# A change to a kernel

A Trainium2 kernel in Tile. Each change is traced through the code before it is run; then its result is given, and at the end why.

## The inputs

From the reference program:

~~~python
D_MODEL = 2048
BATCH = 1
SEQ = 512
DEPTH = 1
HEAD_DIM = 128
N_HEADS = D_MODEL // HEAD_DIM
N_HEADS_A = N_HEADS // 2
N_HEADS_B = N_HEADS - N_HEADS_A
WIDTH_A = N_HEADS_A * HEAD_DIM
WIDTH_B = N_HEADS_B * HEAD_DIM
DIL_CONFIGS = ((128, 1), (512, 4), (2048, 16))
DIL_BLOCK = 128
NSA_KV_GROUPS = 2
NSA_HPG = N_HEADS_B // NSA_KV_GROUPS
KV_WIDTH_B = NSA_KV_GROUPS * HEAD_DIM
CMP_BLOCK = 32
CMP_STRIDE = 16
CMP_HIDDEN = 2 * HEAD_DIM
SEL_BLOCK = 64
SEL_TOP_N = 16
SEL_FORCED_LOCAL = 2
SEL_Q_CHUNK = 64
FORCE_BONUS = 1.0e3
WIN_SIZE = 512
WIN_BLOCK = 128
N_GATES = 3
FFN_HIDDEN = -(-(8 * D_MODEL) // (3 * 256)) * 256
RMS_EPS = 1e-6
NEG_INF = -1e30
COL_SIZES = (WIDTH_A, WIDTH_A, WIDTH_A,
             WIDTH_B,
             KV_WIDTH_B, KV_WIDTH_B,
             KV_WIDTH_B, KV_WIDTH_B,
             KV_WIDTH_B, KV_WIDTH_B,
             N_HEADS_B * N_GATES)
P_IN = sum(COL_SIZES)
kernel_name = "hybrid_dilated_nsa_swiglu_block"
def setup_inputs(seed: int = 0) -> dict:
    key = jax.random.key(seed)
    ks = jax.random.split(key, 20)
    f32 = jnp.float32
    nrm = lambda k, shape, fan_in: jax.random.normal(k, shape, f32) * (fan_in ** -0.5)
    gain = lambda k, shape: 1.0 + 0.02 * jax.random.normal(k, shape, f32)
    return {
        "x": jax.random.normal(ks[0], (BATCH, SEQ, D_MODEL), f32),
        "norm1_g": gain(ks[1], (DEPTH, D_MODEL)),
        "w_in": nrm(ks[2], (DEPTH, D_MODEL, P_IN), D_MODEL),
        "cmp_pe_k": 0.1 * jax.random.normal(ks[3], (DEPTH, CMP_BLOCK, HEAD_DIM), f32),
        "cmp_w1_k": nrm(ks[4], (DEPTH, CMP_BLOCK * HEAD_DIM, CMP_HIDDEN), CMP_BLOCK * HEAD_DIM),
        "cmp_w2_k": nrm(ks[5], (DEPTH, CMP_HIDDEN, HEAD_DIM), CMP_HIDDEN),
        "cmp_pe_v": 0.1 * jax.random.normal(ks[6], (DEPTH, CMP_BLOCK, HEAD_DIM), f32),
        "cmp_w1_v": nrm(ks[7], (DEPTH, CMP_BLOCK * HEAD_DIM, CMP_HIDDEN), CMP_BLOCK * HEAD_DIM),
        "cmp_w2_v": nrm(ks[8], (DEPTH, CMP_HIDDEN, HEAD_DIM), CMP_HIDDEN),
        "grp_norm_a": gain(ks[9], (DEPTH, WIDTH_A)),
        "grp_norm_b": gain(ks[10], (DEPTH, WIDTH_B)),
        "w_out": nrm(ks[11], (DEPTH, WIDTH_A + WIDTH_B, D_MODEL), WIDTH_A + WIDTH_B),
        "norm2_g": gain(ks[12], (DEPTH, D_MODEL)),
        "w_gate": nrm(ks[13], (DEPTH, D_MODEL, FFN_HIDDEN), D_MODEL),
        "w_up": nrm(ks[14], (DEPTH, D_MODEL, FFN_HIDDEN), D_MODEL),
        "w_down": nrm(ks[15], (DEPTH, FFN_HIDDEN, D_MODEL), FFN_HIDDEN),
        "final_g": gain(ks[16], (D_MODEL,)),
    }
def setup_inputs(seed=0):
    import zlib
    import numpy as np
    out = dict(_drawn_inputs(seed))
    spreads = {}
    factors = {'norm1_g': 2.71,
     'cmp_pe_k': 8.0,
     'grp_norm_a': 15.389,
     'grp_norm_b': 15.802,
     'norm2_g': 5.2,
     'final_g': 8.433,
     'cmp_pe_v': 3.109}
    for name, (base, spread) in spreads.items():
        noise = np.random.default_rng([zlib.crc32(name.encode()), seed]).standard_normal(out[name].shape)
        drawn = base * np.exp(spread * noise) if base else spread * noise
        out[name] = __import__('jax').numpy.asarray(drawn.astype(out[name].dtype))
    for name, factor in factors.items():
        out[name] = (out[name] * factor).astype(out[name].dtype)
    return out
~~~

## The kernel

This version passes the check below. Parts that the changes do not touch are left out, as marked.

~~~python
import math
from collections import deque
from contextlib import ExitStack
import numpy as np
import concourse.bass as bass
import concourse.tile as tile
from concourse import mybir
from concourse._compat import with_exitstack
F32 = mybir.dt.float32
F32R = mybir.dt.float32r
AF = mybir.ActivationFunctionType
OP = mybir.AluOpType
S = 512
D = 2048
KB = D // 128
HD = 128
NH = 8
FF = 5632
FB = FF // 128
PH = 4
PAIRS = 20
NCH = PAIRS // PH
FC = 2 * PAIRS
PASS2 = tuple(8 * b + a for a in range(8) for b in range(2))
EPS = 1e-6
BIG = 1e30
TWO = 2
AHEAD = (1, 2)
CLOSE = (1, 2, 3, 4)
OFF_QA, OFF_KA, OFF_VA, OFF_QB = 0, 1024, 2048, 3072
OFF_KC, OFF_VC, OFF_KS, OFF_VS, OFF_KW, OFF_VW, OFF_G = 4096, 4352, 4608, 4864, 5120, 5376, 5632
SM_G1, SM_G2, SM_GF, SM_GA, SM_GB, SM_PK, SM_PV = 0, 16, 32, 48, 56, 64, 96
NSM = 128
NCMP = 31
MH, ML, WH, WL = 32, 32, 16, 16
W1_AFTER = {"ks": (0, 0), "kw": (0, 3), "vs": (4, 3), "vw": (3, 3)}
def plan():
    p = [("c", u) for u in range(8)]
    n = 0
    for name in ("ks", "kw", "vs", "vw"):
        for half in range(2):
            p.append(("in", name, 0, half))
            for _ in range(W1_AFTER[name][half]):
                p.append(("w1", n))
                n += 1
    for j in range(NH):
        if j == 4:
            for name in ("ks", "kw", "vs", "vw"):
                for half in range(2):
                    p.append(("in", name, 1, half))
        for name in ("qb", "qa", "ka", "va"):
            for half in range(2):
                p.append(("in", name, j, half))
    for half in (1, 0):
        p += [("out", nb, half) for nb in (range(KB) if half else PASS2)]
    p += [("quad", f, q) for f in range(FB) for q in range(4)]
    p += [("dq", c, m, q) for c in range(NCH) for m in range(4) for q in range(4)]
    return p
IN_OFF = {"ks": OFF_KS, "kw": OFF_KW, "vs": OFF_VS, "vw": OFF_VW, "qb": OFF_QB, "qa": OFF_QA,
          "ka": OFF_KA, "va": OFF_VA}
@with_exitstack
def block_kernel(ctx: ExitStack, tc: tile.TileContext, xt, wst, wdn, smalls, wg, w2c, bias, ident_in, out):
# ... lines 63 to 66 left out
    base = ctx.enter_context(tc.tile_pool(name="base", bufs=1))
    wp = ctx.enter_context(tc.tile_pool(name="wp", bufs=1))
    ps = ctx.enter_context(tc.tile_pool(name="ps", bufs=1, space=bass.MemoryType.PSUM))
    scp = ctx.enter_context(tc.tile_pool(name="scp", bufs=1, space=bass.MemoryType.DRAM))
    def placed(pool, n, at, **kw):
        return pool.tile([128, n + 64], F32R, **kw)[:, at:at + n]
    sm = base.tile([128, NSM], F32, name="sm")
    ident = base.tile([128, 128], F32, name="ident")
    ones = base.tile([128, 128], F32, name="ones")
    slot = {x: base.tile([128, KB * S + 64], F32R, name="a" + x) for x in "hl"}
    ah = slot["h"][:, MH:MH + KB * S].rearrange("p (a b) -> p a b", b=S)
    al = slot["l"][:, ML:ML + KB * S].rearrange("p (a b) -> p a b", b=S)
    dve.memset(ones, 1.0)
    act.activation(ident[:, :1], ones[:, :1], AF.Copy)
    warm = ps.tile([128, 512], F32, tag="misc", name="warm")
    for _ in range(12):
        pe.matmul(warm[:, :128], ones, ones, start=True, stop=True)
    raws = {}
    state = {"load": 0, "split": 0}
    LA = 4
    free = {"raw": LA, "rawx": 0}
    tag_of = {}
    n_units = next(u for u, d in enumerate(units) if d[0] == "quad")
    loads = [(u, wst[u], None) for u in range(n_units)]
    for u in range(n_units, len(units), 4):
        a11, a21, a22, a12 = (wst[u + q] for q in range(4))
        loads += [((u, "A11"), a11, None), ((u, "Y"), a21, a22), ((u, "A12"), a12, None), ((u, "X"), a21, a11),
                  ((u, "A22"), a22, None)]
    loads += [(("fin", k), wdn[2 * k:2 * k + 2].rearrange("n p c -> p n c"), None) for k in range(KB // 2)]
    pools = {"raw": wp}
    def load_to(n):
        while state["load"] < min(n, len(loads)):
            tag = max(free, key=lambda t: (free[t], t))
            if not free[tag]:
                return
            free[tag] -= 1
            key, src, more = loads[state["load"]]
            t = pools[tag].tile([128, 1024], F32, tag=tag, name="raw", bufs=LA if tag == "raw" else 2)
            if key in (0, 1):
                for k in range(2):
                    c = slice(512 * k, 512 * k + 512)
                    sp.dma_start(t[:, c], src[:, c])
            elif len(src.shape) == 3:
                sp.dma_start(t.rearrange("p (n c) -> p n c", n=2), src)
            else:
                sp.dma_start(t, src)
            if more is not None:
                pool_e.dma_start(t, more, accum_op=OP.add)
            raws[key] = t
            tag_of[key] = tag
            state["load"] += 1
    def release(key):
        del raws[key]
        free[tag_of[key]] += 1
    late = {}
    lag = deque()
    ring = {}
    def wsplit(n, even):
        if n not in ring:
            ring.pop(n - 3, None)
            ring[n] = wp.tile([128, 2048 + 64], F32R, tag="w", name="w", bufs=3)
        at = MH if even else WH
        return ring[n][:, at:at + 1024], ring[n][:, at + 1024:at + 2048]
    class Job:
        def __init__(self, src, n=None, part=None, prep=None, load=None, dst=None, even=False, done=(), width=1024):
            self.src, self.n, self.part, self.prep, self.load, self.dst = src, n, part, prep, load, dst
            self.even, self.done, self.width = even, done, width
        def first(self):
            if self.load:
                self.load()
            if self.dst:
                self.h, self.l = self.dst()
            else:
                self.h, self.l = wsplit(self.n, self.even)
                if self.part is not None:
                    c = slice(512 * self.part, 512 * self.part + 512)
                    self.h, self.l = self.h[:, c], self.l[:, c]
            act.activation(self.h, self.src(), AF.Copy)
        def second(self):
            dve.tensor_tensor(self.l, self.src(), self.h.bitcast(F32), op=OP.subtract)
            for key in self.done:
                release(key)
    def half_of(u, k):
        return lambda: raws[u][:, 512 * k:512 * k + 512]
    jobs = []
    for u, d in enumerate(units[:n_units]):
        for k in range(2):
            jobs.append(Job(half_of(u, k), load=lambda u=u: load_to(u + 1), even=True, done=(u,) if k else ()))
    n_plain = len(jobs)
    k = 2 * units.index(("out", 0, 1))
    jobs[k + 1], jobs[k + 2] = jobs[k + 2], jobs[k + 1]
    for i, j in enumerate(jobs):
        j.n, j.part = i // 2, i % 2
    def split_to(n):
        while state["split"] < min(n + 1, n_plain + 1):
            i = state["split"]
            if i < n_plain:
                jobs[i].first()
            if i:
                jobs[i - 1].second()
            state["split"] += 1
    wide = {}
    turns = {}
    def mm3(o, wh, wl, mh, ml, start, stop):
        pe.matmul(o, wh, mh, start=start, stop=False)
        pe.matmul(o, wh, ml, start=False, stop=False)
        pe.matmul(o, wl, mh, start=False, stop=stop)
    pos = {"half": 0}
    side_hook = [lambda: None]
    def tick():
        i = pos["half"]
        pos["half"] += 1
        if i < n_plain:
            split_to(i + (AHEAD[i] if i < len(AHEAD) else 3))
        for f in turns.pop(i, ()):
            f()
        load_to(i // 2 + LA + (2 if i // 2 + LA + 2 > n_units else 0) if i < n_plain else len(loads))
        while lag and lag[0][0] <= i:
            lag.popleft()[1]()
        return i
    def next_half():
        i = tick()
        j = jobs[i] if i < n_plain else wide[i]
        return j.h, j.l
    def later(n, f):
        i = len(lag)
        while i and lag[i - 1][0] > pos["half"] + n:
            i -= 1
        lag.insert(i, (pos["half"] + n, f))
    def flush():
        while lag:
            lag.popleft()[1]()
    def run_unit(subs):
        for k in range(0, len(subs), 4):
            h, l = next_half()
            for s in range(4):
                o, mh, ml, st, sp_ = subs[k + s]
                mm3(o, h[:, 128 * s:128 * s + 128], l[:, 128 * s:128 * s + 128], mh, ml, st, sp_)
                if s % 2:
                    side_hook[0]()
    class Rsqrt:
        def __init__(self, cols, width, eps=None):
            nt = len(cols)
            p = ps.tile([128, 512], F32, tag="misc", name="prs")
# ... lines 211 to 213 left out
            rs = base.tile([128, 8, 8], F32, tag="rs", name="rs", bufs=2)
            self.rs = rs
            self.v, self.y, self.z = v, y, z = rs[:, 0, :nt], rs[:, 1, :nt], rs[:, 2, :nt]
            if eps is None:
                dve.tensor_scalar(v, p[:, :32 * nt:32], 1.0 / width, EPS, op0=OP.mult, op1=OP.add)
            else:
                dve.scalar_tensor_tensor(v, p[:, :32 * nt:32], 1.0 / width, eps, op0=OP.mult, op1=OP.add)
            act.activation(y, v, AF.Sqrt)
            dve.reciprocal(y, y)
            dve.scalar_tensor_tensor(z, y, -0.5, v, op0=OP.mult, op1=OP.mult)
            dve.tensor_tensor(z, z, y, op=OP.mult)
            dve.scalar_tensor_tensor(y, z, 1.5, y, op0=OP.add, op1=OP.mult)
        def invert(self):
            dve.tensor_tensor(self.z, self.v, self.y, op=OP.mult)
            dve.tensor_scalar(self.v, self.v, EPS, None, op0=OP.mult)
    class Spread:
        def __init__(self, col, on_act=False):
            self.n = col.shape[-1]
            self.r = base.tile([128, 512], F32, tag="r", name="r", bufs=2)
            for t in range(self.n):
                r = self.r[:, 128 * t:128 * t + 128]
                if on_act:
                    act.activation(r, ident, AF.Copy, scale=col[:, t:t + 1])
                else:
                    dve.tensor_scalar(r, ident, col[:, t:t + 1], None, op0=OP.mult)
        def __call__(self, copy=True, tag="misc", bufs=1):
            pb = ps.tile([128, 512], F32, tag=tag, name="prb", bufs=bufs)
            for t in range(self.n):
                c = slice(128 * t, 128 * t + 128)
                pe.matmul(pb[:, c], ones, self.r[:, c], start=True, stop=True)
            if not copy:
                return pb
            act.activation(self.r[:, :128 * self.n], pb[:, :128 * self.n], AF.Copy)
            return self.r
    def tokens(*accs):
        return [[a[:, 128 * t:128 * t + 128] for a in accs] for t in range(accs[0].shape[-1] // 128)]
    def split_act(i, src, gain):
        act.activation(ah[:, i, :], src, AF.Copy, scale=gain)
        dve.scalar_tensor_tensor(al[:, i, :], src, gain, ah[:, i, :].bitcast(F32), op0=OP.mult,
                                 op1=OP.subtract)
    attn = ExitStack()
    ap_ = attn.enter_context(tc.tile_pool(name="attn", bufs=1))
    osb = ap_.tile([128, KB, S], F32, name="osb")
    gates = ap_.tile([128, 4, 32], F32, name="gates")[:, :, :24]
    kc = ap_.tile([128, 64], F32, name="kc")
    acc = ap_.tile([128, 2, S], F32, name="acc")
    cmp_ = ExitStack()
    cp = cmp_.enter_context(tc.tile_pool(name="cmp", bufs=1))
    kvs = cp.tile([128, 2, 2, 16, 2, 2, 32], F32R, name="kvs")
    wgt = cp.tile([128, KB, 24], F32, name="wgt")
    wgs = cp.tile([128, KB, 2, 24], F32R, name="wgs")
# ... lines 265 to 268 left out
    def tmp(name="tmp"):
        return ap_.tile([128, S], F32, tag="tmp", name=name, bufs=3)
    act.dma_start(sm, smalls)
    xc = {}
    def load_x(k):
        t = tmp("xc")
        sp.dma_start(t, xt[k])
        xc[k] = t
# ... lines 277 to 279 left out
    pc = [ps.tile([128, 512], F32, tag=t, name="pc", bufs=2) for t in ("proj", "proj", "sc", "sc")]
    def square(k, x):
        t = acc[:, 0, :] if k == 0 else cp.tile([128, S], F32, tag="ku", name="xsq", bufs=2)
        act.activation(t, x, AF.Square)
        if k:
            dve.tensor_tensor(acc[:, 0, :], acc[:, 0, :], t, op=OP.add)
    for k in range(KB):
        x = xc.pop(k)
        split_act(k, x, sm[:, SM_G1 + k:SM_G1 + k + 1])
        later(0 if k < KB - 1 else -1, lambda k=k, x=x: square(k, x))
        if k + 2 < KB:
            load_x(k + 2)
# ... lines 292 to 298 left out
    dve.tensor_tensor(wgs[:, :, 1, :], wgt, wgs[:, :, 0, :].bitcast(F32), op=OP.subtract)
    split_to(pos["half"] + 4)
    r1 = Rsqrt(tokens(acc[:, 0, :]), D)
    pg = ps.tile([128, 512], F32, tag="o", name="pg")
    for k in range(KB):
        pe.matmul(pg[:48, :], wgs[:, k, :, :], ah[:, k, :], start=(k == 0), stop=False, skip_group_check=True)
        pe.matmul(pg[:24, :], wgs[:, k, 0, :], al[:, k, :], start=False, stop=(k == KB - 1), skip_group_check=True)
        if k == 11:
            r1 = Spread(r1.y)()
    tasks = deque()
    pend = []
    def kv_low():
        if pend:
            l, u, h = pend.pop()
            dve.tensor_tensor(l, u, h.bitcast(F32), op=OP.subtract)
    def kv_part(s, g, v):
        if not v:
            kv_src[0] = tmp()
            dve.tensor_tensor(kv_src[0].rearrange("p (i c) -> p c i", i=16),
# ... lines 318 to 321 left out
        u = cp.tile([128, S], F32, tag="ku", name="ku", bufs=2)
        uv = u.rearrange("p (i c) -> p i c", i=16)
        n = 32 - v
        if v:
            pool_e.memset(uv[:, :, 31:], 0.0)
        dve.tensor_tensor(uv[:, :, :n], tv[:, :, v:], sm[:, c:c + 16, None].to_broadcast([128, 16, n]), op=OP.add)
        h, l = (kvs[:, s, v, :, i, g, :] for i in range(2))
        act.activation(h, uv, AF.Copy)
        kv_low()
        pend.append((l, uv, h))
    kv_src = [None]
    for s in range(2):
        for g in range(2):
            for v in range(2):
                tasks.append(lambda s=s, g=g, v=v: kv_part(s, g, v))
    def task():
        (tasks.popleft() if tasks else kv_low)()
    side_hook[0] = task
    gated = []
    def gates_in():
        gated.append(tmp())
        dve.tensor_tensor(gated[0][:48, :], pg[:48, :], r1[:48, :], op=OP.mult)
    tasks.insert(2, gates_in)
    def gates_out():
        t = gated[0]
        p = ps.tile([128, 4, 128], F32, tag="misc", name="pgt")
        for b in range(4):
            pe.transpose(p[:, b, :48], t[:48, 128 * b:128 * b + 128], ident[:48, :48])
        act.activation(gates, p[:, :, :24], AF.Copy)
        dve.tensor_tensor(gates, gates, p[:, :, 24:48], op=OP.add)
        act.activation(gates, gates, AF.Sigmoid)
    hid = {}
    def w1_unit(n):
        s, i = divmod(n, 8)
        if n == 0:
            hid[0] = ps.tile([128, 512], F32, tag="t", name="phid", bufs=2)
            hid[1] = ps.tile([128, 512], F32, tag="t", name="phid", bufs=2)
# ... lines 359 to 370 left out
    def compressed(s):
        pt = ps.tile([128, 512], F32, tag="misc", name="phidt")
# ... lines 373 to 386 left out
        p2 = ps.tile([128, 512], F32, tag="misc", name="pcmp")
# ... lines 388 to 400 left out
    def in_unit(p, half):
        run_unit([(p, ah[:, 8 * half + k, :], al[:, 8 * half + k, :], half == 0 and k == 0,
                   half == 1 and k == 7) for k in range(8)])
    def kvq(tag):
        return ap_ if tag[1] in "sw" else late["pool"]
    def evac(p, tag, scale=None, keep=False):
        t = tmp()
        if scale is None:
            dve.tensor_tensor(t, p, r1, op=OP.mult)
        else:
            dve.scalar_tensor_tensor(t, p, scale, r1, op0=OP.mult, op1=OP.mult)
        ph, pl = (MH, ML) if tag[0] == "k" else (WH, WL)
        h = placed(kvq(tag), S, ph, tag=tag + "h", name=tag + "h")
        l = placed(kvq(tag), S, pl, tag=tag + "l", name=tag + "l")
        act.activation(h, t, AF.Copy)
        dve.tensor_tensor(l, t, h.bitcast(F32), op=OP.subtract)
        return (h, l, t) if keep else (h, l)
    def evac_v(p):
        t = tmp()
        dve.tensor_tensor(t, p, r1, op=OP.mult)
        return t
    def v_turn(t, tag):
        p = ps.tile([128, 512], F32, tag="misc", name="pv")
        for b in range(4):
            pe.transpose(p[:, 128 * b:128 * b + 128], t[:, 128 * b:128 * b + 128], ident)
        h = placed(kvq(tag), S, WH, tag=tag + "h", name=tag + "h")
        l = placed(kvq(tag), S, WL, tag=tag + "l", name=tag + "l")
        act.activation(h, p, AF.Copy)
        dve.tensor_tensor(l, p, h.bitcast(F32), op=OP.subtract)
        return (h, l)
    SCALE = -1.0 / math.sqrt(HD)
    def load_bias(i):
        b = late["pool"].tile([128, 640], F32, tag="bias", name="bias", bufs=2)
        sp.dma_start(b, bias[i])
        return b
    class Att:
        def __init__(self, kind, q, k, v, bias_t, gate, o, first, last, done=None):
            self.kind, self.q, self.k, self.v, self.bias = kind, q, k, v, bias_t
            self.gate, self.o, self.first, self.last, self.done = gate, o, first, last, done
            self.e = {}
            self.s_steps = [self.cmp_s] if kind == "cmp" else [lambda: self.s([3]), lambda: self.s([2]),
                                                               lambda: self.s([1, 0])]
            self.t_steps = [self.cmp_t, self.cmp_pv] if kind == "cmp" else [
                lambda: self.t([3]), lambda: self.t([2]), lambda: self.t([1, 0]), self.pv]
        def scale_rows(self, e, den, t, guard):
            if guard:
                dve.tensor_scalar(den, den, 1e-30, None, op0=OP.max)
            dve.reciprocal(den, den)
            if self.gate is None:
                dve.tensor_scalar(e, e, den, None, op0=OP.mult)
            else:
                dve.tensor_scalar(e, e, den, gates[:, t, self.gate:self.gate + 1], op0=OP.mult, op1=OP.mult)
        def s(self, tiles):
            p = ps.tile([128, 512], F32, tag="sc", name="psc", bufs=2)
            e = late["pool"].tile([128, 128 * sum(t + 1 for t in tiles)], F32, tag=f"e{tiles[0]}", name="e")
            st = late["pool"].tile([128, 4], F32, tag="st", name="st", bufs=4)
# ... lines 457 to 477 left out
        def t(self, tiles):
            p = ps.tile([128, 512], F32, tag="t", name="pt", bufs=2)
# ... lines 480 to 493 left out
        def pv(self):
            vh, vl = self.v()
            if self.first:
                self.o["p"] = ps.tile([128, 512], F32, tag="o", name="po")
# ... lines 498 to 507 left out
        def cmp_s(self):
            p = ps.tile([128, 512], F32, tag="sc", name="psc", bufs=2)
            e = late["pool"].tile([128, 4, 32], F32, tag="ec", name="ec")
            e3 = late["e3"]
            st = late["pool"].tile([128, 16], F32, tag="stc", name="stc", bufs=2)
            q = self.q[2]
            for t in range(4):
                pe.matmul(p[:, 32 * t:32 * t + 32], q[:, 128 * t:128 * t + 128], self.k, start=True, stop=True)
            for t in range(4):
                dve.tensor_tensor_reduce(e[:, t, :NCMP], p[:, 32 * t:32 * t + NCMP],
                                         self.bias[:, 512 + 32 * t:512 + 32 * t + NCMP], 1.0, 1e29, OP.add,
                                         OP.min, st[:, t:t + 1])
                act.activation(e[:, t, :NCMP], e[:, t, :NCMP], AF.Exp, bias=st[:, t:t + 1], scale=-1.0,
# ... lines 521 to 527 left out
        def cmp_t(self):
            p = ps.tile([128, 512], F32, tag="t", name="pt", bufs=2)
            for t in range(4):
                pe.transpose(p[:96, 128 * t:128 * t + 128], late["e3"][:, t, :, :], ident)
            src = p.rearrange("p (b q) -> p b q", q=128)
            act.activation(et_h[:96, 0:4, :], src[:96], AF.Copy)
            dve.tensor_tensor(et_h[64:96, 0:4, :], src[64:96], et_h[64:96, 0:4, :].bitcast(F32), op=OP.subtract)
        def cmp_pv(self):
            self.o["p"] = ps.tile([128, 512], F32, tag="o", name="po")
            pe.matmul(self.o["p"], self.v(), et_h[:96, 0:4, :], start=True, stop=False)
    queue = deque()
    now = [0]
    cur = {"s": None, "t": None, "ready": deque(), "turn": 0, "late": 0}
    SLACK = 2
    def step():
        now[0] += 1
        for _ in range(2):
            turn = cur["turn"]
            cur["turn"] ^= 1
            if turn == 0:
                if cur["t"] is None and cur["ready"] and cur["ready"][0][0] + SLACK < now[0]:
                    cur["t"] = cur["ready"].popleft()[1]
                    cur["ti"] = 0
                    cur["tat"] = -9
                a = cur["t"]
                if a is not None:
                    is_pv = cur["ti"] == len(a.t_steps) - 1
                    if is_pv and (cur["tat"] + SLACK + cur["late"] > now[0] or (a.v is not None and not a.v.ready())):
                        continue
                    a.t_steps[cur["ti"]]()
                    cur["tat"] = now[0]
                    cur["ti"] += 1
                    if cur["ti"] == len(a.t_steps):
                        cur["t"] = None
                    return True
            else:
                if cur["s"] is None and queue and len(cur["ready"]) == 0:
                    if isinstance(queue[0], Att):
                        cur["s"] = queue.popleft()
                        cur["si"] = 0
                    else:
                        queue.popleft()()
                        return True
                a = cur["s"]
                if a is not None:
                    t = cur["t"]
                    if t is not None and t.kind != "cmp" and a.kind != "cmp" and cur["ti"] <= cur["si"]:
                        continue
                    a.s_steps[cur["si"]]()
                    cur["si"] += 1
                    if cur["si"] == len(a.s_steps):
                        cur["s"] = None
                        cur["ready"].append((now[0], a))
                    return True
        return False
    def idle():
        return not queue and cur["s"] is None and cur["t"] is None and not cur["ready"]
    class V:
        def __init__(self, x=None):
            self.x = x
        def ready(self):
            return self.x is not None
        def __call__(self):
            return self.x
    first_acc = {0: True, 1: True}
    def head_done(i, grp):
        def f(p):
            act.activation(osb[:, i, :], p, AF.Copy)
            a = acc[:, grp, :]
            if first_acc[grp]:
                act.activation(a, p, AF.Square)
                first_acc[grp] = False
            else:
                t = tmp("osq")
                act.activation(t, p, AF.Square)
                pool_e.tensor_tensor(a, a, t, op=OP.add)
        return f
    def proj_block(upto=None):
        return ps.tile([128, 512], F32, tag="proj", name="pp", bufs=2)
    kv = {}
    n1 = 0
    def kv_group(g, w1):
        nonlocal n1
        for name in ("ks", "kw", "vs", "vw"):
            p = proj_block()
            for half in range(2):
                in_unit(p, half)
                if w1:
                    if name == "ks" and half == 0:
                        gates_out()
                    if W1_AFTER[name][half]:
                        while tasks or pend:
                            task()
                    for _ in range(W1_AFTER[name][half]):
# ... lines 622 to 627 left out
            else:
                kv[name] = V()
                t = evac_v(p)
                queue.append(lambda t=t, name=name, v=kv[name]: setattr(v, "x", v_turn(t, name)))
    kv_group(0, True)
    cmp_.close()
    late["pool"] = attn.enter_context(tc.tile_pool(name="attn2", bufs=1))
    et_h = placed(late["pool"], 13 * 128, MH, name="et_h").rearrange("p (a b) -> p a b", b=128)
    et_l = placed(late["pool"], 13 * 128, ML, name="et_l").rearrange("p (a b) -> p a b", b=128)
    late["e3"] = late["pool"].tile([128, 4, 3, 32], F32, name="ecs")
# ... lines 638 to 643 left out
    for j in range(NH):
# ... lines 645 to 650 left out
        for half in range(2):
            in_unit(p, half)
        q = evac(p, "qb", SCALE, True)
        o = {}
        queue.append(Att("cmp", q, kc[:, 32 * g:32 * g + 32],
                         V(et_h[:96, 7 + 3 * g, :]), bb, 3 * j, o, True, False))
        queue.append(Att("sel", q, kv["ks"], kv["vs"], bb, 3 * j + 1, o, False, False))
        queue.append(Att("win", q, kv["kw"], kv["vw"], bb, 3 * j + 2, o, False, True, head_done(8 + j, 1)))
        p = proj_block()
        for half in range(2):
# ... lines 661 to 663 left out
        for half in range(2):
            in_unit(p, half)
        k = evac(p, "ka")
        v = V()
        queue.append(Att("dil", q, k, v, ba, None, {}, True, True, head_done(j, 0)))
        p = proj_block()
        for half in range(2):
            in_unit(p, half)
            if j == NH - 1 and half == 0:
                cur["late"] = 1
                for i in range(8):
                    later(i // 2, lambda i=i: split_act(i, osb[:, 8 + i, :], sm[:, SM_GB + i:SM_GB + i + 1]))
        t = evac_v(p)
        queue.append(lambda t=t, v=v: setattr(v, "x", v_turn(t, "va")))
    ORDER0 = ("P1", "P5", "P2", "P7", "P4", "P6", "P3")
    ORDER = ("P1", "P5", "P6", "P2", "P7", "P3", "P4")
    def at(i, f):
        turns.setdefault(i, []).append(f)
    def quad_jobs(u, order, even):
        def raw(k):
            return lambda: raws[u, k]
        def comb(k):
            def f():
                dve.tensor_tensor(raws[u, "Y"], raws[u, "Y"], raws[u, k], op=OP.add)
                release((u, k))
            return f
        r = {"P1": Job(raw("A11"), even=even), "P5": Job(raw("Y")), "P6": Job(raw("Y"), prep=comb("A11")),
             "P2": Job(raw("A12")), "P7": Job(raw("X"), done=((u, "X"),)),
             "P3": Job(raw("Y"), prep=comb("A12"), done=((u, "Y"),)), "P4": Job(raw("A22"), done=((u, "A22"),))}
        return [r[p] for p in order]
    def kept(nb):
        def f():
            t, n = ("B11", "T1", "B21", "T4", "")[nb // 2 % 5], nb % 2 + (2 if nb > 9 else 0)
            return tuple(slot[t + x][:, WH + 512 * n:WH + 512 * n + 512] for x in "hl")
        return f
    sched = [("g", f, 0) for f in range(FB)] + [("d", c, m) for c in range(NCH) for m in range(4)]
    now_at = n_plain
    for i, (kind, f, m) in enumerate(sched):
        for job in quad_jobs(n_units + 4 * i, ORDER if i else ORDER0, i in (1, 2) or i % 8 == 5):
            job.n = now_at // 2
            wide[now_at] = job
            at(now_at - 4, job.first)
            at(now_at - 3, job.second)
            if job.prep:
                at(now_at - 5, job.prep)
            now_at += 2
    for i in turns:
        if i % 2:
            turns[i].sort(key=lambda f: f.__name__ != "second")
    for nb in range(KB):
        job = wide[now_at] = Job(lambda nb=nb: raws["fin", nb // 2][:, 512 * (nb % 2):512 * (nb % 2) + 512],
                                 dst=kept(nb), done=(("fin", nb // 2),) if nb % 2 else ())
        at(now_at - 4, job.first)
        at(now_at - 3, job.second)
        now_at += 1
    def out_unit(half, tag="proj"):
        p = ps.tile([128, 512], F32, tag=tag, name="pab", bufs=2)
        c = 8 - 8 * half
        run_unit([(p, ah[:, c + k, :], al[:, c + k, :], k == 0, k == 7) for k in range(8)])
        return p
    rest = {}
    def close_attention():
        side_hook[0] = lambda: None
        def norms():
            r = rest["r"] = Rsqrt(tokens(acc[:, 0, :]) + tokens(acc[:, 1, :]), NH * HD)
            r.invert()
        def turn_a():
            rest["a"] = Spread(rest["r"].z[:, :4])
        def turn_q():
            r = rest["r"]
            rest["a"] = rest["a"](False, "o")
            dve.tensor_tensor(r.z[:, 4:], r.y[:, 4:], r.z[:, :4], op=OP.mult)
            rest["q"] = Spread(r.z[:, 4:])
        def close():
            rest["q"] = rest["q"]()
            attn.close()
            ffn = rest["ffn"] = ctx.enter_context(tc.tile_pool(name="ffn", bufs=1))
            for name in ("B11", "T1", "B21", "T4"):
                for x in "hl":
                    slot[name + x] = ffn.tile([128, 2048 + 64], F32R, name=name + x)
                term[name] = tuple(slot[name + x][:, at:at + 2048].rearrange("p (a b) -> p a b", b=256)
                                   for x, at in (("h", MH), ("l", ML)))
            rest["hs"] = ffn.tile([128, KB, S], F32, name="hs")
# ... lines 747 to 750 left out
            for nb, p in pab:
                later(nb // 2, lambda nb=nb, p=p: add_b(nb, p))
        for i in range(8):
            later(i // 2, lambda i=i: split_act(8 + i, osb[:, i, :], sm[:, SM_GA + i:SM_GA + i + 1]))
        for n, f in zip(CLOSE, (norms, turn_a, turn_q, close)):
            later(n, f)
    def last_steps():
        step()
        if idle():
            close_attention()
    def add_b(nb, p):
        h = rest["hs"][:, nb, :]
        dve.tensor_tensor(h, h, rest["a"], op=OP.mult)
        dve.tensor_tensor(p, p, rest["q"], op=OP.mult)
        dve.tensor_tensor(h, h, p, op=OP.add)
    side_hook[0] = last_steps
    term = {}
    pab = []
    first = [ps.tile([128, 512], F32, tag="proj", name="pab", bufs=2) for _ in range(2)]
    run_unit([(first[n], ah[:, 4 * k + s, :], al[:, 4 * k + s, :], k == 0 and s == 0, k == 1 and s == 3)
              for k in range(2) for n in range(2) for s in range(4)])
    pab.extend(enumerate(first))
    for nb in range(2, KB):
        while "hs" not in rest and (nb == 4 and not idle() or nb == 2 and (queue or cur["s"])):
            step()
        p = out_unit(1, ("proj", "sc", "t")[nb // 2 % 3])
        if "hs" in rest:
            later(0, lambda nb=nb, p=p: add_b(nb, p))
        else:
            pab.append((nb, p))
    rab, hs, ffn = rest["r"], rest["hs"], rest["ffn"]
    for i, name in enumerate(("T3", "T2", "B22")):
        term[name] = tuple(a[:, 4 * i:4 * i + 4, :].rearrange("p a (b c) -> p (a b) c", c=256) for a in (ah, al))
    def ft(name="ft"):
        return ffn.tile([128, S], F32, tag="ft", name=name, bufs=2)
    sacc = ft("sacc")
    LO, HI = slice(0, 256), slice(256, 512)
    def gain2(nb):
        return sm[:, SM_G2 + nb:SM_G2 + nb + 1]
    def high(name, n, src, gain=1.0):
        act.activation(term[name][0][:, n, :], src, AF.Copy, scale=gain)
    def low(name, n, src, gain=None):
        h, l = (a[:, n, :] for a in term[name])
        if gain is None:
            dve.tensor_tensor(l, src, h.bitcast(F32), op=OP.subtract)
        else:
            dve.scalar_tensor_tensor(l, src, gain, h.bitcast(F32), op0=OP.mult, op1=OP.subtract)
    def terms(nb):
        h, k, n = hs[:, nb, :], hs[:, nb % 8, :], nb % 8
        g, gk = gain2(nb), gain2(nb % 8)
        sq = ps.tile([128, S], F32, tag="sc", name="sq", bufs=2)
        t = ps.tile([128, S], F32, tag="t", name="tm", bufs=2)
        def stt(o, a, b, op):
            dve.scalar_tensor_tensor(o, a, b, t[:, LO] if op != OP.bypass else t[:, HI], op0=OP.mult, op1=op)
        def sums():
            if nb:
                dve.tensor_tensor(sacc, sacc, sq, op=OP.add)
        def squares():
            act.activation(sq if nb else sacc, h, AF.Square)
        if nb < 8:
            def s1():
                dve.tensor_tensor(t[:, LO], h[:, LO], h[:, HI], op=OP.subtract)
                squares()
                high("B11", n, h[:, LO], g)
                high("T1", n, t[:, LO], g)
            def s2():
                sums()
                low("B11", n, h[:, LO], g)
                low("T1", n, t[:, LO], g)
            return [s1, s2]
        def s1():
            squares()
            act.activation(t[:, LO], k[:, HI], AF.Copy, scale=gk)
            high("B21", n, h[:, LO], g)
        def s2():
            dve.scalar_tensor_tensor(t[:, LO], h[:, HI], g, t[:, LO], op0=OP.mult, op1=OP.subtract)
            sums()
            low("B21", n, h[:, LO], g)
            high("T3", n, t[:, LO])
        def s3():
            dve.scalar_tensor_tensor(t[:, HI], k[:, LO], gk, t[:, LO], op0=OP.mult, op1=OP.add)
            low("T3", n, t[:, LO])
            high("T2", n, t[:, HI], -1.0)
        def s4():
            dve.scalar_tensor_tensor(t[:, LO], h[:, LO], g, t[:, HI], op0=OP.mult, op1=OP.subtract)
            low("T2", n, t[:, HI], -1.0)
            high("T4", n, t[:, LO], -1.0)
        def s5():
            low("T4", n, t[:, LO], -1.0)
        return [s1, s2, s3, s4, s5]
    for i in range(KB):
        nb = PASS2[i]
        p = out_unit(0)
        later(0, lambda nb=nb, p=p: dve.tensor_tensor(hs[:, nb, :], hs[:, nb, :], p, op=OP.add))
        for i, f in enumerate(terms(nb)):
            later(i + 1, f)
    for n in range(8):
        later(4 + n, lambda n=n: high("B22", n, hs[:, 8 + n, HI], gain2(8 + n)))
        later(5 + n, lambda n=n: low("B22", n, hs[:, 8 + n, HI], gain2(8 + n)))
    OPERAND = {"P1": "B11", "P2": "B21", "P3": "B22", "P4": "T4", "P5": "T1", "P6": "T2", "P7": "T3"}
    BANK = {"P1": "E", "P6": "E", "P7": "E", "P4": "E", "P5": "F", "P3": "F", "P2": "G"}
    TAG = {"E": "proj", "F": "sc", "G": "t"}
    BANK0 = {"P1": ("a", "proj"), "P2": ("a", "proj"), "P7": ("P7", "proj"), "P5": ("P5", "o"), "P4": ("P4", "sc"),
             "P6": ("P6", "sc"), "P3": ("P3", "t")}
    st = {}
    def mm(o, wh, wl, mh, ml, start, stop):
        pe.matmul(o, wh, mh, start=start, stop=False, skip_group_check=True)
        pe.matmul(o, wh, ml, start=False, stop=False, skip_group_check=True)
        pe.matmul(o, wl, mh, start=False, stop=stop, skip_group_check=True)
    def product(kind, f, m, name):
        if kind == "g" and not f:
            key, tag = BANK0[name]
        else:
            key = BANK[name]
            tag = TAG[key]
        new = name in ("P1", "P5", "P2") or (key == name)
        if new and not (name == "P2" and key == "a"):
            st[key] = ps.tile([128, 512], F32, tag=tag, name=key, bufs=1 if tag == "o" else 2)
        else:
            new = False
        p = st[key]
        th, tl = term[OPERAND[name]]
        for k in range(2):
            i = tick()
            job = wide[i - k]
            for s in range(4):
                c = slice(512 * k + 128 * s, 512 * k + 128 * s + 128)
                n = 4 * k + s if kind == "g" else 4 * ((f + 1) % 2) + s
                o = p[:, 256 * k:256 * k + 256] if kind == "d" else p[:, :256]
                mm(o, job.h[:, c], job.l[:, c], th[:, n, :], tl[:, n, :], new and k == 0 and s == 0, k == 1 and s == 3)
    def add(o, a, b):
        dve.tensor_tensor(o, a, b, op=OP.add)
    def sub(o, a, b):
        dve.tensor_tensor(o, a, b, op=OP.subtract)
    stage = [a[:, 12:16, :].rearrange("p a b -> p (a b)") for a in (ah, al)]
    scr = [scp.tile([128, 14 * 1024], F32, name=f"scr{c}") for c in range(NCH)]
    def st_high(k, n, src):
        act.activation(stage[0][:, 256 * k:256 * k + 256 * n], src, AF.Copy)
    def st_low(k, n, src):
        c = slice(256 * k, 256 * k + 256 * n)
        dve.tensor_tensor(stage[1][:, c], src, stage[0][:, c].bitcast(F32), op=OP.subtract)
    def stt(o, a, b):
        dve.scalar_tensor_tensor(o, a, -1.0, b, op0=OP.mult, op1=OP.subtract)
    def store(i):
        for x in range(2):
            d = scr[i // PH].rearrange("p (x n s c) -> p x n s c", x=2, n=7, s=PH)[:, x, :, i % PH, :]
            sp.dma_start(d, stage[x][:, :1792].bitcast(F32).rearrange("p (n c) -> p n c", c=256))
    NAMES = ("B11", "T1", "B21", "B22", "T2", "T3", "T4")
    def fetch(c, name, x):
        k = 7 * x + NAMES.index(name)
        n = 4 * ((c + 1) % 2)
        sp.dma_start(term[name][x][:, n:n + 4, :].bitcast(F32), scr[c][:, 1024 * k:1024 * k + 1024].rearrange("p (a b) -> p a b", b=256))
    def pair_terms(f, u):
        def even1():
            st["v"] = ps.tile([128, 512], F32, tag="o", name="v")
            act.activation(st["v"][:, HI], u[:, HI], AF.Copy)
        def even2():
            sub(u[:, HI], u[:, LO], u[:, HI])
            st_high(0, 2, u)
        def even3():
            act.activation(st["v"][:, LO], u[:, HI], AF.Copy)
            st_low(0, 2, u)
        def odd1():
            st_high(2, 2, u)
            v = st["v"]
            sub(v[:, HI], u[:, HI], v[:, HI])
            stt(v[:, LO], v[:, LO], u[:, HI])
        def odd2():
            st_low(2, 2, u)
            v = st["v"]
            st_high(4, 2, v)
            stt(u[:, LO], v[:, LO], u[:, LO])
        def odd3():
            st_high(6, 1, u[:, LO])
            st_low(4, 2, st["v"])
            st_low(6, 1, u[:, LO])
        for i, g in enumerate((odd1, odd2, odd3) if f % 2 else (even1, even2, even3)):
            later(i, g)
        if f % 2:
            later(5, lambda: store(f // 2))
    def hidden(f, u):
        h, l = ah[:, 12 + f % PH, :], al[:, 12 + f % PH, :]
        later(0, lambda: act.activation(h, u, AF.Copy, scale=-1.0))
        later(1, lambda: dve.scalar_tensor_tensor(l, u, -1.0, h.bitcast(F32), op0=OP.mult, op1=OP.subtract))
    def gate(f, name):
        p = {k: st[k] for k in "EFG" if k in st}
        def x(k):
            return p[k][:, :256]
        def g1():
            st["g"] = ft()
            act.activation(st["g"][:, LO], x("E"), AF.Copy)
        def g5():
            st["u"] = ft()
            act.activation(st["u"][:, HI], x("F"), AF.Copy)
        def g6():
            act.activation(st["g"][:, HI], x("E"), AF.Copy)
        def g2():
            add(st["g"][:, LO], st["g"][:, LO], x("G"))
        def g7():
            add(st["u"][:, HI], st["u"][:, HI], x("E"))
        def g3():
            g = st["g"]
            add(g[:, HI], g[:, HI], x("F"))
            dve.tensor_tensor(g, g, st["r2"], op=OP.mult)
            act.activation(g, g, AF.Silu)
            later(0, lambda: dve.tensor_tensor(st["u"][:, HI], st["u"][:, HI], g[:, HI], op=OP.mult))
        def g4():
            dve.tensor_tensor(st["u"][:, LO], x("E"), st["g"][:, LO], op=OP.mult)
        later(0, {"P1": g1, "P5": g5, "P6": g6, "P2": g2, "P7": g7, "P3": g3, "P4": g4}[name])
        if name == "P4":
            later(0, lambda: after_gate(f))
    def after_gate(f):
        (pair_terms if f < FC else hidden)(f, st["u"])
    def gate0(name):
        p = dict(st)
        def x(k):
            return p[k][:, :256]
        def g1():
            st["g"] = ft()
            act.activation(st["g"][:, LO], x("a"), AF.Copy)
        def g6():
            g, u = st["g"], st["u"]
            add(g[:, HI], g[:, LO], x("P6"))
            dve.tensor_tensor(g[:, LO], x("a"), st["r2"][:, LO], op=OP.mult)
            add(u[:, LO], g[:, HI], x("P7"))
            add(u[:, HI], u[:, LO], x("P5"))
            add(u[:, LO], u[:, LO], x("P4"))
            add(g[:, HI], g[:, HI], x("P5"))
        def g3():
            g, u = st["g"], st["u"]
            add(g[:, HI], g[:, HI], x("P3"))
            dve.tensor_tensor(g[:, HI], g[:, HI], st["r2"][:, HI], op=OP.mult)
            act.activation(g, g, AF.Silu)
            later(0, lambda: (dve.tensor_tensor(u, u, g, op=OP.mult), after_gate(0)))
        if name in ("P1", "P6", "P3"):
            later(1 if name == "P6" else 0, {"P1": g1, "P6": g6, "P3": g3}[name])
    def down(m, name):
        p = {k: st[k].rearrange("p (a b) -> p a b", b=256) for k in "EFG" if k in st}
        n1, n2 = slice(2 * m, 2 * m + 2), slice(8 + 2 * m, 10 + 2 * m)
        n, c, op = {"P1": (n1, LO, sub), "P5": (n2, HI, add), "P6": (n1, HI, sub), "P2": (n1, LO, sub),
                    "P7": (n2, HI, add), "P3": (n1, HI, sub), "P4": (n2, LO, add)}[name]
        h = hs[:, n, c]
        later(0, lambda: op(h, h, p[BANK[name]]))
    def scale_in(nb):
        dve.tensor_tensor(hs[:, nb, :], hs[:, nb, :], st["inv"], op=OP.mult)
    for kind, f, m in sched:
        order = ORDER if kind == "d" or f else ORDER0
        for i, name in enumerate(order):
            product(kind, f, m, name)
            if kind == "d":
                down(m, name)
                k = 7 * m + i
                if k % 2 and f + 1 < NCH:
                    later(1, lambda c=f + 1, k=k: fetch(c, OPERAND[ORDER[k // 4]], k // 2 % 2))
            elif f:
                gate(f, name)
                if f <= KB and name == "P2":
                    later(1, lambda nb=f - 1: scale_in(nb))
                if f == FB - 1:
                    for x in range(2):
                        later(x, lambda name=name, x=x: fetch(0, OPERAND[name], x))
            else:
                if name == "P7":
                    r = st["rs2"] = Rsqrt(tokens(sacc), D, rab.v[:, :4])
                    r.invert()
                    dve.tensor_tensor(r.z, r.z, rab.y[:, :4], op=OP.mult)
                    later(1, lambda r=r: st.update(inv=Spread(r.z, True), r2=Spread(r.y)))
                if name == "P6":
                    st["inv"] = st["inv"](False)
                    act.activation(st["rs2"].rs[:, 7, :1], ones[:, :1], AF.Silu)
                    st["r2"] = st["r2"](tag="t", bufs=2)
                    st["u"] = ft()
                gate0(name)
    def last():
# ... lines 1025 to 1030 left out
        def scaled(r, nb, n, th):
            h = hs[:, nb:nb + n, (LO, HI)[th]]
            o = h
            if th:
                if nb % 4 == 0:
                    st["o"] = wp.tile([128, 1024], F32, tag="raw", name="scaled", bufs=LA)
                o = st["o"].rearrange("p (a b) -> p a b", b=256)[:, nb % 4:nb % 4 + n, :]
            dve.tensor_tensor(o, h, r[:, None, :256].to_broadcast([128, n, 256]), op=OP.mult)
            sp.dma_start(out[th, :, nb:nb + n, :], o)
        def square(nb, th):
            c = (LO, HI)[th]
            h = hs[:, nb, c]
            if nb == 0:
                act.activation(sacc[:, c], h, AF.Square)
            else:
                t = sqt[:, (LO, HI)[nb % 2]]
                act.activation(t, h, AF.Square)
                if nb < KB - 1:
                    (dve if nb > 12 else pool_e).tensor_tensor(sacc[:, c], sacc[:, c], t, op=OP.add)
            act.activation(h, h, AF.Copy, scale=sm[:, SM_GF + nb:SM_GF + nb + 1])
        r = None
        for th in range(2):
            c = (LO, HI)[th]
            for nb in range(KB):
                p = ps.tile([128, 512], F32, tag=("proj", "sc", "t")[nb % 3], name="pl", bufs=2)
                if not th:
                    w[nb] = next_half()
                wh, wl = w[nb]
                for i in range(PH):
                    mm3(p[:, :256], wh[:, 128 * i:128 * i + 128], wl[:, 128 * i:128 * i + 128],
                        ah[:, 12 + i, c], al[:, 12 + i, c], i == 0, i == PH - 1)
                if th and nb == 3:
                    r = Rsqrt(tokens(sacc[:, LO], sqt[:, HI]), D, eps[:, :2])
                h = hs[:, nb, c]
                for _ in range((1, 0, 2)[(2, 4).index(nb) + 1 if th and nb in (2, 4) else 0]):
                    if sq:
                        square(*sq.popleft())
                dve.tensor_tensor(h, h, p[:, :256], op=OP.add)
                sq.append((nb, th))
                if th and nb == 4:
                    r = Spread(r.y)
                if th and nb == 5:
                    r = r()
                    todo.extend((r, k, 2, 0) for k in range(0, KB, 2))
# ... lines 1075 to 1082 left out
    flush()
    last()
def _constants():
    ident = np.eye(128, dtype=np.float32)
# ... lines 1087 to 1100 left out
def _layout(a):
# ... lines 1102 to 1106 left out
    w1 = [np.asarray(a[k])[0] for k in ("cmp_w1_k", "cmp_w1_v")]
    wd = w_down.reshape(FB, 128, KB, 128)
    wst = np.empty((len(units), 128, 1024), np.float32)
    def cols(w, c, half):
        return w[1024 * half:1024 * half + 1024, c:c + 128].reshape(8, 128, 128).transpose(1, 0, 2)
# ... lines 1112 to 1140 left out
_OUT = (2, 128, KB, 256)
def kernel(**inputs):
# ... lines 1143 to 1148 left out
    for name, a in laid.items():
        arrays[f"in_{name}_dram"] = a
        args.append(nc.dram_tensor(f"in_{name}_dram", a.shape, mybir.dt.from_np(a.dtype),
                                   kind="ExternalInput").ap())
    args.append(nc.dram_tensor("out_0_dram", _OUT, F32, kind="ExternalOutput").ap())
    with tile.TileContext(nc) as tc:
# ... lines 1155 to 1160 left out
~~~

## The check

Each version is built for the chip and then run in the instruction-level simulator with its race detector on. The run must end, and the outputs must be finite and agree with the reference within bounds. A version can fail by a data race, a semaphore race, a deadlock, NaN or inf, wrong values, a read of memory that it has not written, or a refusal by the build. The simulator fills memory that was never written with NaN and refuses most reads of bytes that still belong to an earlier tile. Tile gives a tile its slot at its first write; tiles of one tag take their slots in the order in which the code first writes them, while other ready work may be reordered; a deadlock over slots is found when the kernel is built.

## Change 1, to the kernel above

~~~diff
--- before.py
+++ after.py
@@ -21,6 +21,7 @@
 PAIRS = 20
 NCH = PAIRS // PH
 FC = 2 * PAIRS
+OWN = (FB - 1, FB)
 PASS2 = tuple(8 * b + a for a in range(8) for b in range(2))
 EPS = 1e-6
 BIG = 1e30
@@ -90,7 +91,7 @@
     loads = [(u, wst[u], None) for u in range(n_units)]
     for u in range(n_units, len(units), 4):
         a11, a21, a22, a12 = (wst[u + q] for q in range(4))
-        loads += [((u, "A11"), a11, None), ((u, "Y"), a21, a22), ((u, "A12"), a12, None), ((u, "X"), a21, a11),
+        loads += [((u, "A11"), a11, None), ((u, "Y"), a21, a22), ((u, "A12"), a12, None), ((u, "X"), a21, None if (u - n_units) // 4 in OWN else a11),
                   ((u, "A22"), a22, None)]
     loads += [(("fin", k), wdn[2 * k:2 * k + 2].rearrange("n p c -> p n c"), None) for k in range(KB // 2)]
     pools = {"raw": wp}
@@ -167,6 +168,7 @@
             state["split"] += 1
     wide = {}
     turns = {}
+    soon = {}
     def mm3(o, wh, wl, mh, ml, start, stop):
         pe.matmul(o, wh, mh, start=start, stop=False)
         pe.matmul(o, wh, ml, start=False, stop=False)
@@ -178,7 +180,7 @@
         pos["half"] += 1
         if i < n_plain:
             split_to(i + (AHEAD[i] if i < len(AHEAD) else 3))
-        for f in turns.pop(i, ()):
+        for f in soon.pop(i, []) + turns.pop(i, []):
             f()
         load_to(i // 2 + LA + (2 if i // 2 + LA + 2 > n_units else 0) if i < n_plain else len(loads))
         while lag and lag[0][0] <= i:
@@ -679,16 +681,17 @@
     ORDER = ("P1", "P5", "P6", "P2", "P7", "P3", "P4")
     def at(i, f):
         turns.setdefault(i, []).append(f)
-    def quad_jobs(u, order, even):
+    def quad_jobs(u, order, even, own):
         def raw(k):
             return lambda: raws[u, k]
-        def comb(k):
+        def comb(k, to="Y", last=True):
             def f():
-                dve.tensor_tensor(raws[u, "Y"], raws[u, "Y"], raws[u, k], op=OP.add)
-                release((u, k))
+                dve.tensor_tensor(raws[u, to], raws[u, to], raws[u, k], op=OP.add)
+                if last:
+                    release((u, k))
             return f
-        r = {"P1": Job(raw("A11"), even=even), "P5": Job(raw("Y")), "P6": Job(raw("Y"), prep=comb("A11")),
-             "P2": Job(raw("A12")), "P7": Job(raw("X"), done=((u, "X"),)),
+        r = {"P1": Job(raw("A11"), even=even), "P5": Job(raw("Y")), "P6": Job(raw("Y"), prep=comb("A11", last=not own)),
+             "P2": Job(raw("A12")), "P7": Job(raw("X"), prep=comb("A11", "X") if own else None, done=((u, "X"),)),
              "P3": Job(raw("Y"), prep=comb("A12"), done=((u, "Y"),)), "P4": Job(raw("A22"), done=((u, "A22"),))}
         return [r[p] for p in order]
     def kept(nb):
@@ -699,7 +702,7 @@
     sched = [("g", f, 0) for f in range(FB)] + [("d", c, m) for c in range(NCH) for m in range(4)]
     now_at = n_plain
     for i, (kind, f, m) in enumerate(sched):
-        for job in quad_jobs(n_units + 4 * i, ORDER if i else ORDER0, i in (1, 2) or i % 8 == 5):
+        for job in quad_jobs(n_units + 4 * i, ORDER if i else ORDER0, i == 2 or i % 4 == 1, i in OWN):
             job.n = now_at // 2
             wide[now_at] = job
             at(now_at - 4, job.first)
@@ -863,6 +866,8 @@
         else:
             key = BANK[name]
             tag = TAG[key]
+            if kind == "g" and f == 1:
+                tag = {"E": "t", "G": "proj"}.get(key, tag)
         new = name in ("P1", "P5", "P2") or (key == name)
         if new and not (name == "P2" and key == "a"):
             st[key] = ps.tile([128, 512], F32, tag=tag, name=key, bufs=1 if tag == "o" else 2)
@@ -956,7 +961,10 @@
             later(0, lambda: dve.tensor_tensor(st["u"][:, HI], st["u"][:, HI], g[:, HI], op=OP.mult))
         def g4():
             dve.tensor_tensor(st["u"][:, LO], x("E"), st["g"][:, LO], op=OP.mult)
-        later(0, {"P1": g1, "P5": g5, "P6": g6, "P2": g2, "P7": g7, "P3": g3, "P4": g4}[name])
+        if name in ("P1", "P5", "P6") and (f, name) != (1, "P5"):
+            soon.setdefault(pos["half"], []).append({"P1": g1, "P5": g5, "P6": g6}[name])
+        else:
+            later(0, {"P5": g5, "P2": g2, "P7": g7, "P3": g3, "P4": g4}[name])
         if name == "P4":
             later(0, lambda: after_gate(f))
     def after_gate(f):
@@ -1000,8 +1008,13 @@
             if kind == "d":
                 down(m, name)
                 k = 7 * m + i
-                if k % 2 and f + 1 < NCH:
-                    later(1, lambda c=f + 1, k=k: fetch(c, OPERAND[ORDER[k // 4]], k // 2 % 2))
+                if f + 1 < NCH:
+                    if f:
+                        due = [k // 2] if k % 2 else []
+                    else:
+                        due = [n for n in range(14) if k == 7 + n * 3 // 2]
+                    for n in due:
+                        later(1, lambda c=f + 1, n=n: fetch(c, OPERAND[ORDER[n // 2]], n % 2))
             elif f:
                 gate(f, name)
                 if f <= KB and name == "P2":
~~~

### Trace

1. Hunks in order.
   - `OWN = (43, 44)`: a new constant naming two quads.
   - `loads`: for those quads X is a plain load of `a21`, with no accumulating DMA of `a11`.
   - `soon`: a new dict, drained in `tick` ahead of `turns`.
   - `quad_jobs`: takes `own`; `comb` takes a target and a release flag. For own quads P6 keeps A11, and P7 gets a prep that adds A11 to X.
   - `sched` loop: the `even` pattern changes (P1's offset in tag `w`).
   - `product`: at f == 1, E takes tag `t` and G takes tag `proj` (PSUM).
   - `gate`: g1, g5 and g6 go through `soon`, except g5 at f = 1.
   - down loop: for c = 0 the fetches are placed at other k.

2. Index of the own quads. In `loads`, `(u - n_units) // 4` is the quad number. `sched` holds 44 gate entries and then the down ones, and `quad_jobs(n_units + 4 * i, ..., i in OWN)` uses the same number. Quad 43 is the last gate and quad 44 is the down step (0, 0). Both sides agree, so no quad lacks its A11 or receives it twice.

3. Values of the own quads. Let T be the first half index of a quad. Job number k has prep at T+2k-5, `first` at T+2k-4 and `second` at T+2k-3. With ORDER P1,P5,P6,P2,P7,P3,P4:
   - P1 reads A11 at T-4 and T-3.
   - P5 reads Y at T-2 and T-1.
   - P6's prep at T-1 does Y += A11. It comes after P5's `second`, because the odd lists are sorted with `second` first.
   - P7's prep at T+3 does X += A11, then releases A11.
   - P7's `first` reads X at T+4.
   
   X becomes a21 + a11, the sum that the accumulating DMA made. The add is an fp32 SBUF-to-SBUF VectorE op in place with identical patterns. The Trainium skill's vector engine page warns of SBUF inputs that start in different quadrants; both tiles here cover all 128 partitions and start at partition 0.

4. Could holding A11 four halves longer starve the loads, so that `raws[u, k]` is missing? The slots are 4 of `raw` and 2 of `rawx`, if the unseen lines of `close` enable the latter as `bufs=... else 2` indicates. In steady state five tiles of a quad and the next A11 fill six slots. An ordinary quad releases A11 at T-1, X and A12 at T+5, Y at T+7, and A22 at T+9. For quad 43 the A11 release moves to T+3, so Y of quad 44 is issued at T+3; P5 of quad 44 needs it at T+12. A12 and X follow at T+5, A22 at T+7, and A11 of quad 45 at T+9. For quad 44, with T' = T+14, A11 leaves at T'+3 and Y of quad 45 is issued then, while its first read is at T'+12. X of quad 44 is issued at T+5 and its prep runs at T'+3 = T+17. Every key exists before its read. Each reuse is issued after the last access of the old tile, because `release` follows the add inside `f` or the subtract inside `second`.

5. `even` only picks offset 32 or 16 in a tile of 2048+64. Both halves end at 2080 or 2064, below 2112. `wsplit` is called once per P1 job, and the matmuls take `job.h` and `job.l` from that call. No reader uses the other offset.

6. `soon` timing. `gate` runs after `product`, when `pos["half"]` is the next half, and that `tick` pops exactly that key. Both `pop` defaults are lists, so the concatenation is legal. g1 therefore stays in the same tick and moves ahead of `turns` and the lag. E accumulates P1, then P6. g1 must read E before P6 writes it: g1 is emitted at P5's first tick and P6's matmuls come two ticks later. g6 is emitted at P2's first tick, before P7. g5 reads F at P6's first tick, before P3 adds to F.

7. Does running ahead of the lag let an `ft` slot be taken while a tile of the previous f still has accessors to come? With i0 the first tick of f's P1, for f ≥ 2: g4 of f-1 and `after_gate` run at i0; `pair_terms` queues at i0+1, i0+2 and i0+3. g1 allocates at i0+2, and the old g was last read by g4 at i0. g5 allocates at i0+4, and the old u is last read by even3 or odd3 at i0+3. For f ≥ 41 `hidden` ends at i0+2. Allocation comes strictly later in each case.

8. f = 1 is the odd case. `gate0`'s g3 runs at i0 and queues `u*g` with `after_gate(0)` at i0+1. Then even1..even3 fall at i0+2, i0+3 and i0+4. A g5 in `soon` at i0+4 would precede even3, but `(f, name) != (1, "P5")` keeps it in the lag; even3 was inserted earlier with the same due tick, and `later` inserts equals behind. g1 at i0+2 reuses g0's slot, last touched at i0+1. The remaining dict still holds every name that reaches the else branch.

9. PSUM tags at f = 1. `proj` was given P1's "a" and then P7; `t` was given r2's broadcast bank and then P3. E of f=1 takes a `t` bank: r2's bank was copied out by ScalarE in `Spread.__call__` before P3's product. G of f=1 takes `proj`: bank "a" was last read in `gate0`'s g6. E of f=2 takes P7's bank, last read in the same g6. G of f=2 takes P3's bank, read by g3 at i0. G of f=3 takes E of f=1, which g4 finished. E of f=3 takes G of f=1, which g2 finished. Every old tile has its last access emitted before the new first write, so no cycle forms. `bufs` stays 2 for both tags, and no bank is added.

10. Accumulation state of those banks. Each new E, F or G still opens with `start` through `new and k == 0 and s == 0`. By the Trainium skill's PSUM page that clears the whole bank's bits over the quadrants written, so moving to another bank brings in no stale sum. `gate` reads by key `st["E"]`, not by tag, so its readers follow the move.

11. Fetches for c = 1. `7 + n*3//2` gives k = 7, 8, 10, 11, 13, 14, 16, 17, 19, 20, 22, 23, 25, 26 for n = 0..13: all distinct and at most 27, so 14 fetches of 7 names × 2. For f ≥ 1, n = k//2 gives `ORDER[n // 2]` = `ORDER[k // 4]` and `n % 2` = `k // 2 % 2`, as before.

12. Overlap of those fetches. c = 1 lands at n = 0..3, while c = 0 products read `4 * ((0+1) % 2) + s` = 4..7. The half 0..3 was last read in f = 43 products, emitted earlier. The last fetch (k = 26) has `later(1)` and comes out in the second tick of k = 27, ahead of any c = 1 product; B11, needed first, is fetched at k = 7 and 8. The source `scr[1]` is filled by pairs 4..7, stored by about f = 16.

13. Queue order. g1, g5 and g6 now precede a `first` on ScalarE. Each waits only on matmuls already emitted, and those need splits from earlier ticks. The chain points backwards only.

14. Weighing. The riskiest new access is g5's first write of a new `ft` slot from `soon`, and the exception for f = 1 closes it, together with the i0+3 bound for later f. The second is the longer life of A11, closed by the slot count of step 4, which rests partly on unseen `close` lines. No fault was found, so the forecast is a pass.

Verdict before the run: it passes the check (chance of passing: 90 in 100).

### Result

The version passed the check. It also gave the right result on a Trainium2 chip.

## Why change 1 passed

A near version deadlocked:

~~~text
DeadlockException: Deadlock detected!
Tile raw_7512 (needed by I-7513, InstDMACopy from kernel.py::113) is waiting for a slot of tag 'rawx' of pool 'ffn' (bufs=2); all of that tag's slots are held by raw_7228, raw_7267.
Tile ft_7492 (needed by I-7493, InstActivation from kernel.py::949) is waiting for a slot of tag 'ft' (without tag= or offset=, a tile's tag is its name) of pool 'ffn' (bufs=2); all of that tag's slots are held by ft_7386, ft_7459.
If the tiles on a line above must be live at the same time, raise bufs= for their tag or give some of them another tag.
  line 1167, in kernel: with tile.TileContext(nc) as tc:
~~~

From that version to this one:

~~~diff
--- before.py
+++ after.py
@@ -962,8 +962,8 @@
         def g4():
             dve.tensor_tensor(st["u"][:, LO], x("E"), st["g"][:, LO], op=OP.mult)
-        if name in ("P1", "P5", "P6"):
+        if name in ("P1", "P5", "P6") and (f, name) != (1, "P5"):
             soon.setdefault(pos["half"], []).append({"P1": g1, "P5": g5, "P6": g6}[name])
         else:
-            later(0, {"P2": g2, "P7": g7, "P3": g3, "P4": g4}[name])
+            later(0, {"P5": g5, "P2": g2, "P7": g7, "P3": g3, "P4": g4}[name])
         if name == "P4":
             later(0, lambda: after_gate(f))
~~~

The easiest place to break was the two-slot `ft` tag at f = 1. Gate 0 finishes late: its `g3` runs at i0, the first tick of f = 1. It queues `dve.tensor_tensor(u, u, g, op=OP.mult), after_gate(0)` for i0+1, so even1 to even3 of u0 fall at i0+2, i0+3 and i0+4.

`g5` opens a new tile with `st["u"] = ft()`, also at i0+4. `tick` drains `soon` before `lag`, so from `soon` it would be emitted ahead of even3, which still reads u0. The condition `and (f, name) != (1, "P5")` keeps `g5` in `lag`, where `later` inserts an equal due tick behind even3.

The near version lacks only that condition and the `"P5": g5` entry that the else branch then needs. Its message shows ft_7492, first written by the activation I-7493, waiting while ft_7386 and ft_7459 hold both slots. By allocation order these are likely u0 and the g of f = 1. u0 could be freed only after even3, which stands behind `g5`. The `rawx` wait is likely downstream: weight splits on ScalarE queue behind the blocked `g5`.

The deciding rule comes from the message and the stated Tile slot rule: a first write waits for a slot, so where the engines issue their instructions in the order written, as in this kernel, the old holder's last access must not stand behind it. From f = 2 on, u's last access is at i0+3 at the latest, before i0+4.

The trace in hindsight. The forecast was right, and step 8 decided it: it computed i0+4 for both even3 and `g5` and named the condition that separates them.

Step 13 is false: "Each waits only on matmuls already emitted". `g1` and `g5` also first-write a new `ft` tile, so each waits for one of two slots as well; the near version's I-7493 waits for exactly that.

Step 4 rested in part on the left-out `close` lines for the two `rawx` slots; the message confirms `rawx` with bufs=2 in pool `ffn`. The pass settles its doubt about the longer life of A11, and the f = 1 bank moves of step 9. The other numbers recount correctly.

To carry over. When an evacuation that opens a rotating tile is moved to an earlier emission point, list the last access of the tile whose slot it takes, tick by tick. Do this separately for the first iteration after a differently timed prologue, including the order within one tick.
